# A change to a kernel

A Trainium2 kernel in Tile for eight cores. Each change is traced through the code before it is run; then its result is given, and at the end why.

## The inputs

From the reference program:

~~~python
D_MODEL = 1024
BATCH = 1
SEQ = 256
DEPTH = 2
N_EVEN = (DEPTH + 1) // 2
N_ODD = DEPTH // 2
EPS = 1e-6
GRID_W = 64
MEM_LEN = 256
MEM_HEADS = 4
MEM_HEAD_DIM = 64
MEM_WIDTH = MEM_HEADS * MEM_HEAD_DIM
NA_HEADS = 12
NA_HEAD_DIM = 64
NA_WIDTH = NA_HEADS * NA_HEAD_DIM
NA_WIN_ROWS = 8
NA_WIN_COLS = 16
NA_QBLOCK = 16
NA_BAND = 32
GLA_HEADS = 4
GLA_DK = 96
GLA_DV = 192
GLA_KW = GLA_HEADS * GLA_DK
GLA_VW = GLA_HEADS * GLA_DV
GLA_GATE_RANK = 16
GLA_GATE_NORM = 16.0
GLA_CHUNK = 64
D_FF = 2816
N_EXPERTS = 8
TOP_K = 2
D_FF_EXPERT = 3584
MOE_BLOCK = 256
MIX_WIDTH = NA_WIDTH + MEM_WIDTH
EVEN_IN = 3 * NA_WIDTH + MEM_WIDTH
ODD_IN = 2 * GLA_KW + 2 * GLA_VW + 2 * GLA_GATE_RANK + MEM_WIDTH
kernel_name = "hybrid_natten_gla_moe_encoder"
_drawn_inputs = setup_float32
def setup_float32(seed: int = 0) -> dict:
    key = jax.random.key(0)
    ks = iter(jax.random.split(key, 32))
    D = D_MODEL
    def nrm(shape, scale):
        return scale * jax.random.normal(next(ks), shape, jnp.float32)
    def gain(shape):
        return 1.0 + nrm(shape, 0.02)
    return {
        "x": nrm((BATCH, SEQ, D), 1.0),
        "mem": nrm((BATCH, MEM_LEN, D), 1.0),
        "even_norm1": gain((N_EVEN, D)),
        "even_w_in": nrm((N_EVEN, D, EVEN_IN), D ** -0.5),
        "even_rpb": nrm((N_EVEN, NA_HEADS, 2 * NA_WIN_ROWS - 1, 2 * NA_WIN_COLS - 1), 0.2),
        "even_w_out": nrm((N_EVEN, MIX_WIDTH, D), MIX_WIDTH ** -0.5),
        "even_norm2": gain((N_EVEN, D)),
        "even_w_gate": nrm((N_EVEN, D, D_FF), D ** -0.5),
        "even_w_up": nrm((N_EVEN, D, D_FF), D ** -0.5),
        "even_w_down": nrm((N_EVEN, D_FF, D), D_FF ** -0.5),
        "odd_norm1": gain((N_ODD, D)),
        "odd_w_in": nrm((N_ODD, D, ODD_IN), D ** -0.5),
        "odd_w_gk_fwd": nrm((N_ODD, GLA_GATE_RANK, GLA_KW), GLA_GATE_RANK ** -0.5),
        "odd_b_gk_fwd": nrm((N_ODD, GLA_KW), 0.1),
        "odd_w_gk_bwd": nrm((N_ODD, GLA_GATE_RANK, GLA_KW), GLA_GATE_RANK ** -0.5),
        "odd_b_gk_bwd": nrm((N_ODD, GLA_KW), 0.1),
        "odd_g_norm": gain((N_ODD, GLA_DV)),
        "odd_w_out": nrm((N_ODD, MIX_WIDTH, D), MIX_WIDTH ** -0.5),
        "odd_norm2": gain((N_ODD, D)),
        "odd_w_router": nrm((N_ODD, D, N_EXPERTS), D ** -0.5),
        "odd_w_gate": nrm((N_ODD, N_EXPERTS, D, D_FF_EXPERT), D ** -0.5),
        "odd_w_up": nrm((N_ODD, N_EXPERTS, D, D_FF_EXPERT), D ** -0.5),
        "odd_w_down": nrm((N_ODD, N_EXPERTS, D_FF_EXPERT, D), D_FF_EXPERT ** -0.5),
        "mem_norm": gain((D,)),
        "w_mem_kv": nrm((D, 2 * MEM_WIDTH), D ** -0.5),
        "final_norm": gain((D,)),
    }
def setup_float32(seed=0):
    import zlib
    import numpy as np
    out = dict(_drawn_inputs(seed))
    spreads = {}
    factors = {'even_norm1': 2.964,
     'odd_b_gk_fwd': 17.678,
     'mem_norm': 8.0,
     'final_norm': 21.973,
     'even_norm2': 5.982,
     'odd_w_gk_fwd': 7.024,
     'odd_w_gk_bwd': 8.0,
     'odd_b_gk_bwd': 8.0,
     'odd_g_norm': 59.508,
     'odd_norm2': 8.0,
     'odd_norm1': 2.762}
    for name, (base, spread) in spreads.items():
        noise = np.random.default_rng([zlib.crc32(name.encode()), seed]).standard_normal(out[name].shape)
        drawn = base * np.exp(spread * noise) if base else spread * noise
        out[name] = __import__('jax').numpy.asarray(drawn.astype(out[name].dtype))
    for name, factor in factors.items():
        out[name] = (out[name] * factor).astype(out[name].dtype)
    return out
def setup_inputs():
    return {k: jnp.asarray(v).astype(jnp.bfloat16) for k, v in setup_float32(0).items()}
~~~

## The kernel

This version passes the check below. Parts that the changes do not touch are left out, as marked.

~~~python
from concourse import mybir
import concourse.bass as bass
import numpy as np
A = mybir.AluOpType
F = mybir.ActivationFunctionType
AX = mybir.AxisListType
bf = mybir.dt.bfloat16
f32 = mybir.dt.float32
i32 = mybir.dt.int32
hp = mybir.dt.float16
ALL = ("core_a", "core_b", "hbm")
# ... lines 12 to 18 stand in the diff
        "odd_w_up": (None, ALL, None, None),
        "odd_w_down": (None, ALL, None, None),
# ... lines 21 to 26 left out
def _const_table():
    p = np.arange(128)
    c64 = p // 64
    row, col = p[:, None], p[None, :]
    ident = np.eye(128)
# ... lines 32 to 36 left out
    first, second = (p < 64)[None, :], (p >= 64)[None, :]
# ... lines 38 to 49 left out
def kernel(tc, ins, outs):
    nc = tc.nc
    V, S, T, G, SP = nc.vector, nc.scalar, nc.tensor, nc.gpsimd, nc.sync
# ... lines 53 to 55 left out
    ds = bass.ds
# ... lines 57 to 59 left out
    ordered = contextlib.ExitStack()
    with es:
        P = es.enter_context(tc.sbuf_pool(name="persist", bufs=1))
        pp = es.enter_context(tc.psum_pool(name="ps", bufs=1))
        def bank(dt=f32):
            n = 512 if dt == f32 else 1024
            return pp.tile([128, n], dt, name="b", tag="b", bufs=8)
        wg = P.tile([128, 8, 3584], bf, name="wg")
        wu = P.tile([128, 8, 3584], bf, name="wu")
        cst = P.tile([128, table.shape[1]], bf, name="cst")
        C = {k: cst[:, a:b] for k, (a, b) in offs.items()}
        ident = C["ident"]
        identh = P.tile([128, 128], hp, name="identh")
        idf = P.tile([128, 128], f32, name="idf")
# ... lines 74 to 76 left out
        iota = P.tile([128, 256], bf, name="iota")
# ... lines 78 to 83 left out
        EXP_LN, EXP_TANH = "natural_log_exp_and_others", "exp_and_others"
        def small(n, name, dt=f32):
            return P.tile([128, n], dt, name=name)
        def rsqrt(ss, n, mul, name, keep=False):
            x = small(n, name + "x")
            y = small(n, name + "y")
            V.tensor_scalar(x[:], ss, mul, EPS, op0=A.mult, op1=A.add)
            G.tensor_tensor(y[:], x[:], mhalf[:, 0:n], op=A.pow)
            return x if keep else None, y
        mhalf = small(2, "mhalf")
        G.memset(mhalf[:], -0.5)
        def rsqrt_act(ss, mul, name):
            x, y = small(2, name + "x"), small(2, name + "y")
            S.activation(x[:], ss, F.Ln, bias=epsc[:], scale=mul)
            S.activation(y[:], x[:], F.Exp, scale=-0.5)
            return y
        def exchange(dst, src, pattern, kind="repeat", then=()):
            with tc.collective(replica_groups=GROUPS, shared_outs=[dst], sems=1) as cc:
                (recv,) = cc.sems
                inc = cc.remote_dma_broadcast_einops(dst, src, remote_sem=recv, **{kind: pattern})
                for d in then:
                    tc.keep_in_program_order(G.memset(d, 0.0))
                cc.wait_inc(recv, inc, acquire=[dst])
        wgs = ins["odd_w_gate"][0, 0].rearrange("(k p) n -> p k n", p=128)
        wus = ins["odd_w_up"][0, 0].rearrange("(k p) n -> p k n", p=128)
# ... lines 109 to 115 stand in the diff
            for d, s_ in chunks[:n]:
                SP.dma_start(out=d, in_=s_)
            del chunks[:n]
        Ectx = contextlib.ExitStack()
        E = Ectx.enter_context(tc.sbuf_pool(name="early", bufs=1))
        E1ctx = contextlib.ExitStack()
        E1 = E1ctx.enter_context(tc.sbuf_pool(name="stage1", bufs=1))
        ordered.enter_context(tc.manual_schedule(engines={ET.PE, ET.DVE, ET.Activation, ET.SP}))
        x = ins["x"]
        mem = ins["mem"]
        x_sb = E1.tile([128, 2, 1024], bf, name="x_sb")
        SP.dma_start(out=x_sb[:, 0, :], in_=x[0, 0:128, :])
        SP.dma_start(out=x_sb[:, 1, :], in_=x[0, 128:256, :])
        SP.dma_start(out=cst[:, 0:320], in_=ctab[:, 0:320])
        mem_sb = E1.tile([128, 2, 1024], bf, name="mem_sb")
        SP.dma_start(out=mem_sb[:], in_=mem[0].rearrange("(t p) d -> p t d", p=128))
        pid = SP.partition_id()
        jj = SP.snap(pid // 2)
        hf = SP.snap(pid % 2)
        pidv = V.partition_id()
# ... lines 136 to 144 stand in the diff
        wkv = E1.tile([128, 8, 128], bf, name="wkv")
# ... lines 146 to 164 stand in the diff
        wo1 = E.tile([128, 4, 2, 128], bf, name="wo1")
        w_o = ins["even_w_out"][0]
        SP.dma_start(out=wo1[:, :, 0, :], in_=w_o[0:768, :].rearrange("(j r) n -> r j n", j=4)[0:128])
        SP.dma_start(out=wo1[0:64, :, 1, :], in_=w_o[0:768, :].rearrange("(j r) n -> r j n", j=4)[128:192])
        SP.dma_start(out=wo1[64:128, :, 1, :], in_=w_o[768:1024, :].rearrange("(j r) n -> r j n", j=4))
        wgu = E.tile([128, 8, 704], bf, name="wgu")
        SP.dma_start(out=wgu[:, :, 0:352], in_=ins["even_w_gate"][0].rearrange("(k p) n -> p k n", p=128))
        SP.dma_start(out=wgu[:, :, 352:704], in_=ins["even_w_up"][0].rearrange("(k p) n -> p k n", p=128))
        wd = E.tile([128, 3, 1024], bf, name="wd")
        wdv = ins["even_w_down"][0]
        def load_down():
# ... lines 176 to 190 stand in the diff
        G.memset(wgk[96:128, :], 0.0)
        bgk = E.tile([128, 192], bf, name="bgk")
        gnb = E.tile([128, 96], bf, name="gnb")
        wo2 = E.tile([128, 8, 128], bf, name="wo2")
        w_o2 = ins["odd_w_out"][0]
        wr = P.tile([128, 8], bf, name="wr")
        g4own = P.tile([128, 1], bf, name="g4own")
        gfin = P.tile([128, 128], bf, name="gfin")
        def load_odd2():
            SP.dma_start(out=wgk[96:112, 0:96], in_=ins["odd_w_gk_fwd"][0][:, ds(jj * 96, 96)])
            SP.dma_start(out=wgk[112:128, 96:192], in_=ins["odd_w_gk_bwd"][0][:, ds(jj * 96, 96)])
            SP.dma_start(out=bgk[:, 0:96], in_=ins["odd_b_gk_fwd"][0, ds(jj * 96, 96)].partition_broadcast(128))
            SP.dma_start(out=bgk[:, 96:192], in_=ins["odd_b_gk_bwd"][0, ds(jj * 96, 96)].partition_broadcast(128))
            SP.dma_start(out=gnb[:], in_=ins["odd_g_norm"][0, ds(hf * 96, 96)].partition_broadcast(128))
            SP.dma_start(out=wo2[0:96], in_=w_o2[0:768, :].rearrange("(r p) n -> p r n", p=96))
            SP.dma_start(out=wo2[96:128], in_=w_o2[768:1024, :].rearrange("(r p) n -> p r n", p=32))
            SP.dma_start(out=wr[:], in_=ins["odd_w_router"][0][ds(pid * 128, 128), :])
            SP.dma_start(out=g4own[:], in_=ins["odd_norm2"][0, ds(pid * 128, 128)].unsqueeze(1))
            SP.dma_start(out=gfin[:], in_=ins["final_norm"][ds(pid * 128, 128)].partition_broadcast(128))
        zz = E.tile([128, 512], bf, name="zz")
        G.memset(zz[:], 0.0)
        def warm(n):
            b = bank()
            for _ in range(n):
                T.matmul(b[:], zz[:, 0:128], zz[:], start=True, stop=True)
        warm(6)
        pg = bank(bf)
        gT = P.tile([128, 40], f32, name="gT")
        T.transpose(pg[:, 0:40], graw[:], ident[0:40, 0:40])
        sx, smm = small(2, "sx"), small(2, "smm")
        ux = E1.tile([128, 2, 1024], hp, name="ux")
        um = E1.tile([128, 2, 1024], hp, name="um")
        S.activation(ux[:, 0, :], x_sb[:, 0, :], F.Square, accum_out=sx[:, 0:1])
        V.tensor_copy(identh[:], ident)
        V.scalar_tensor_tensor(ux[:, 1, :], x_sb[:, 1, :], 1.0, x_sb[:, 1, :], op0=A.mult, op1=A.mult, accum_out=sx[:, 1:2])
        rx = rsqrt_act(sx[:], 1.0 / 1024, "rx")
        for t in range(2):
            S.activation(um[:, t, :], mem_sb[:, t, :], F.Square, accum_out=smm[:, t:t + 1])
        rm = rsqrt_act(smm[:], 1.0 / 1024, "rm")
# ... lines 230 to 232 left out
        def transposed(u, gcol, name):
            uT = E1.tile([128, 8, 256], hp, name=name)
            for g in range(4):
                b = bank(hp)
                for t in range(2):
                    for k in range(2):
                        o = k * 256 + t * 128
                        T.transpose(b[:, o:o + 128], u[:, t, (2 * g + k) * 128:(2 * g + k + 1) * 128], identh[:])
                if g % 2 == 0:
                    V.tensor_tensor(uT[:, 2 * g:2 * g + 2, :], b[:, 0:512].rearrange("p (k f) -> p k f", k=2),
                                    gT[:, gcol + 2 * g:gcol + 2 * g + 2].unsqueeze(2).to_broadcast([128, 2, 256]), op=A.mult)
                else:
                    for k in range(2):
                        S.activation(uT[:, 2 * g + k, :], b[:, k * 256:(k + 1) * 256], F.Copy, scale=gT[:, gcol + 2 * g + k:gcol + 2 * g + k + 1])
            return uT
# ... lines 248 to 289 stand in the diff
            V.reciprocal(rc[:, u:u + 1], sm[:, u:u + 1])
            V.tensor_scalar(Pm[:, u, :], Pm[:, u, :], rc[:, u:u + 1], None, op0=A.mult)
# ... lines 292 to 318 stand in the diff
            for kt in range(2):
                o = (u % 2) * 256 + kt * 128
                T.transpose(ptr[u // 2][:, o:o + 128], Pm[:, u, kt * 128:(kt + 1) * 128], identh[:])
            if u % 2:
                (S.copy, V.tensor_copy)[u // 2](PT[:, u - 1:u + 1].rearrange("p u a b -> p (u a b)"), ptr[u // 2][:, 0:512])
        po = bank()
        for u in range(4):
            lo, ti = LO[u], TI[u]
            for kt in range(2):
                lhs = v1[:, kt, u * 64:(u + 1) * 64] if u < 3 else vm[:, kt, :]
# ... lines 329 to 335 left out
        wguh, wih = (w[:].bitcast(hp) for w in (wgu, wi))
# ... lines 337 to 359 left out
        E2 = E2ctx.enter_context(tc.sbuf_pool(name="stage2", bufs=1, reuse_waits="tile"))
# ... lines 361 to 375 left out
        _, r2 = rsqrt(bst2[:, 0:2], 2, 1.0 / 1024, "r2")
# ... lines 377 to 381 left out
            T.matmul(put[1][:, 0:352], ev2[:, k, 128:256], wguh[:, k, 352:704], start=k == 0, stop=k == 7)
        r2h, r2c = small(2, "r2h"), small(2, "r2c")
# ... lines 384 to 404 stand in the diff
            for f in range(2):
                for i in range(3):
# ... lines 407 to 412 stand in the diff
        warm(7)
        h2 = P.tile([128, 256], f32, name="h2")
        h2b = E2.tile([128, 256], hp, name="h2b")
        pd = bank()
        for r in range(8):
            T.matmul(pd[:, 0:256], identh[:], rcv1[:, r, :], start=r == 0, stop=r == 7)
# ... lines 419 to 426 stand in the diff
            T.matmul(pkz[:, 0:256], wih[:, k, 0:128], ev4[:, k, :], start=k == 0, stop=k == 7)
        zT = E2.tile([128, 256], hp, name="zT")
        kT2 = E2.tile([96, 256], hp, name="kT2")
        qT2 = E2.tile([96, 256], hp, name="qT2")
        bst = stat_T(ev4, "r3")
# ... lines 432 to 435 left out
        r3 = rsqrt_act(bst[:, 0:2], 1.0 / 1024, "r3")
        ex3 = small(2, "ex3")
# ... lines 438 to 447 stand in the diff
            V.scalar_tensor_tensor(z[:, t, :], pz2[:, t * 192:(t + 1) * 192], r3[:, t:t + 1], bgk[:], op0=A.mult, op1=A.add)
            S.activation(az[:, t, :], z[:, t, :], F.Abs)
        S.activation(az[:], az[:], F.Exp, scale=-1.0)
        S.activation(az[:], az[:], F.Ln, bias=1.0)
# ... lines 452 to 478 stand in the diff
        pF = [bank(), bank()]
# ... lines 480 to 485 stand in the diff
                T.matmul(pB[:, t * 96:(t + 1) * 96], ev4[:, k, t * 128:(t + 1) * 128], wih[:, k, 288:384], start=k == 0, stop=k == 7)
        ep, em = [], []
        for d in range(2):
            a = E2.tile([96, 512], bf, name="ep%d" % d)
            b = E2.tile([96, 256], bf, name="em%d" % d)
            S.activation(a[:], pF[d][0:96, :], F.Exp)
# ... lines 492 to 500 stand in the diff
            m = V.tensor_tensor
            m(a[:, 128:384], a[:, 128:384], qT2[:], op=A.mult)
            m(a[:, 0:128], a[:, 0:128], (kT2, qT2)[d][:, 0:128], op=A.mult)
            m(b[:], b[:], kT2[:], op=A.mult)
            m(a[:, 384:512], a[:, 384:512], (qT2, kT2)[d][:, 128:256], op=A.mult)
# ... lines 506 to 513 left out
            if d == 0:
# ... lines 515 to 525 stand in the diff
        for a_ in range(2):
            V.tensor_tensor(AT[:, a_ * 384:a_ * 384 + 128], pX[:, a_ * 384:a_ * 384 + 128], C["fwd"], op=A.mult)
        V.tensor_tensor(YT[:], pY[:, 0:128].rearrange("p (a b) -> p a b", a=2), C["below"].unsqueeze(1).to_broadcast([128, 2, 64]), op=A.mult)
        pt = bank(hp)
        for t in range(2):
            for kt in range(2):
                T.transpose(pt[:, t * 256 + kt * 128:t * 256 + (kt + 1) * 128], P2[:, t, kt * 128:(kt + 1) * 128], identh[:])
# ... lines 533 to 552 left out
        S.activation(xo2[:], xo2[:], F.Ln)
        S.activation(ro[:], xo2[:], F.Exp, scale=-0.5)
        mix2 = E2.tile([128, 2, 128], bf, name="mix2")
# ... lines 556 to 558 left out
        for t in range(2):
            V.scalar_tensor_tensor(mix2[:, t, 0:96], po2[:, ds(hfv * 96 + t * 192, 96)], ro[:, t:t + 1], gg[:, t, :], op0=A.mult, op1=A.mult)
            T.transpose(pm[:, t * 128:(t + 1) * 128], mix2[:, t, :], ident)
# ... lines 562 to 570 stand in the diff
        pT3 = bank()
        for c in range(8):
            T.matmul(pT3[:, 0:256], wo2[:, c, :], ev5[:, c, :], start=c == 0, stop=c == 7)
        h3T = P.tile([128, 256], f32, name="h3T", tag="hA")
        V.tensor_tensor(h3T[:], pT3[:, 0:256], h2[:], op=A.add)
        ph3 = bank()
        for t in range(2):
            T.transpose(ph3[:, t * 128:(t + 1) * 128], h3T[:, t * 128:(t + 1) * 128], idf[:])
        h3 = P.tile([128, 2, 128], f32, name="h3")
        PAY = 128 + 18
        pay = P.tile([128, PAY], f32, name="pay")
# ... lines 582 to 589 left out
        V.tensor_copy(pay[:, 128:PAY], plg[:, 0:18])
        V.tensor_copy(h3[:].rearrange("p a b -> p (a b)"), ph3[:, 0:256])
        junk3 = P.tile([128, 128], bf, name="junk3")
        E2ctx.close()
        Ectx.close()
        Lp = es.enter_context(tc.sbuf_pool(name="late", bufs=1, reuse_waits="tile"))
        ev6 = Lp.tile([128, 8, PAY], f32, name="ev6", tag="ev6")
        exchange(ev6[:], pay[:], "R p f -> S p R f", then=gate_of(len(chunks)))
        load_chunks(len(chunks))
# ... lines 599 to 605 stand in the diff
        m8 = small(16, "m8")
        le = small(2, "le")
        mv = m8[:].rearrange("p (t e) -> p t e", t=2)
        for t in range(2):
            V.max(m8[:, t * 8:(t + 1) * 8], fs[:, t * 8:(t + 1) * 8])
        V.tensor_copy(le[:].unsqueeze(2), fs[:, 0:16].rearrange("p (t e) -> p t e", t=2)[:, :, ds(pidv, 1)])
# ... lines 612 to 616 left out
        T.matmul(pps[:, 1:2], SU, selb[:, 1:2], start=True, stop=False)
# ... lines 618 to 624 stand in the diff
        V.tensor_scalar(pos[:], pps[:, 0:2], 16.0, None, op0=A.mult)
# ... lines 626 to 639 stand in the diff
            V.tensor_tensor(ed[:, 0:2], ed[:, 0:2], r4[:], op=A.mult)
            V.tensor_tensor(ed[:, 2:4], ed[:, 2:4], r4[:], op=A.mult)
            S.activation(ed[:], ed[:], F.Exp)
            V.tensor_scalar(wt[:], ed[:, 2:4], 1.0, None, op0=A.add)
            V.reciprocal(wt[:], wt[:])
            V.tensor_tensor(wt[:], wt[:], ed[:, 0:2], op=A.mult)
# ... lines 646 to 658 stand in the diff
                for s in range(4):
# ... lines 660 to 734 stand in the diff
        ob = Lp.tile([128, 2, 8, 128], bf, name="ob", tag="ob")
        e8 = ev8[:, :, 0:128].bitcast(bf).rearrange("p r (t f) -> p t r f", t=2)
        out = outs[0]
        V.tensor_scalar(ob[:, 0], e8[:, 0], rF[:, 0:1], None, op0=A.mult)
# ... lines 739 to 741 stand in the diff
~~~

## The check

Each version is built for the chip and then run in the instruction-level simulator with its race detector on. The run must end, and the outputs must be finite and agree with the reference within bounds. A version can fail by a data race, a semaphore race, a deadlock, NaN or inf, wrong values, a read of memory that it has not written, or a refusal by the build. The simulator fills memory that was never written with NaN and refuses most reads of bytes that still belong to an earlier tile. Tile gives a tile its slot at its first write; tiles of one tag take their slots in the order in which the code first writes them, while other ready work may be reordered; a deadlock over slots is found when the kernel is built.

## Change 1, to the kernel above

~~~diff
--- before.py
+++ after.py
@@ -12,7 +12,7 @@
 GROUPS = [list(range(8))]
 EPS = 1e-6
 NB = 80
-OVER = (80, 96)
+OVER = (88, 88)
 def input_shard_spec():
     return {
         "odd_w_gate": (None, ALL, None, None),
@@ -109,7 +109,8 @@
         chunks = []
         for c in range(7):
             for t_, s_ in ((wg, wgs), (wu, wus)):
-                chunks.append((t_[:, :, c * 512:(c + 1) * 512], s_[:, :, c * 512:(c + 1) * 512]))
+                for o in (c * 512, c * 512 + 256):
+                    chunks.append((t_[:, :, o:o + 256], s_[:, :, o:o + 256]))
         def gate_of(n):
             return [d[0:1, 0, 0:1] for d, _ in chunks[:n]]
         def load_chunks(n):
@@ -136,9 +137,9 @@
         hfv = V.snap(pidv % 2)
         pidp = T.partition_id()
         hfp = T.snap(pidp % 2)
-        S.preload_act_table_set(EXP_LN)
         graw = E1.tile([40, 128], bf, name="graw")
         S.dma_start(out=graw[0:8, :], in_=ins["even_norm1"][0].rearrange("(k p) -> k p", p=128))
+        S.preload_act_table_set(EXP_LN)
         S.dma_start(out=graw[32:40, :], in_=ins["mem_norm"].rearrange("(k p) -> k p", p=128))
         for i, n in enumerate(["even_norm2", "odd_norm1", "odd_norm2"]):
             S.dma_start(out=graw[8 + i * 8:16 + i * 8, :], in_=ins[n][0].rearrange("(k p) -> k p", p=128))
@@ -146,19 +147,21 @@
         wmv = ins["w_mem_kv"].rearrange("(k p) n -> p k n", p=128)
         SP.dma_start(out=wkv[:, :, 0:64], in_=wmv[:, :, ds(jj * 64, 64)])
         SP.dma_start(out=wkv[:, :, 64:128], in_=wmv[:, :, ds(jj * 64 + 256, 64)])
-        w1 = wu[:, :, 2816:3584]
+        w1 = wu[:, :, 2752:3584]
         win = ins["even_w_in"][0].rearrange("(k p) n -> p k n", p=128)
         SP.dma_start(out=w1[:, :, 0:256], in_=win[:, :, ds(jj * 192, 256)])
         SP.dma_start(out=w1[:, :, 256:512], in_=win[:, :, ds(jj * 192 + 768, 256)])
+        SP.dma_start(out=w1[:, :, 768:832], in_=win[:, :, ds(jj * 64 + 2304, 64)])
         bias = E1.tile([128, 3, 4, 64], bf, name="bias")
         rpb = ins["even_rpb"]
+        pidg = G.partition_id()
+        jjg, hfg = G.snap(pidg // 2), G.snap(pidg % 2)
         for qr in range(2):
             for a_ in range(4):
-                off = (jj * 45 + 7 - hf * 2 - qr + a_) * 31 - 48
+                off = (jjg * 45 + 7 - hfg * 2 - qr + a_) * 31 - 48
                 src = bass.AP(rpb, off, [[1, 64], [465, 3], [1, 64]])
-                SP.dma_start(out=bias[qr * 64:(qr + 1) * 64, :, a_, :], in_=src)
+                G.dma_start(out=bias[qr * 64:(qr + 1) * 64, :, a_, :], in_=src)
         SP.dma_start(out=w1[:, :, 512:768], in_=win[:, :, ds(jj * 192 + 1536, 256)])
-        SP.dma_start(out=w1[:, :, 192:256], in_=win[:, :, ds(jj * 64 + 2304, 64)])
         SP.dma_start(out=cst[:, 320:], in_=ctab[:, 320:])
         xo = E1.tile([128, 2, 128], bf, name="xo")
         SP.dma_start(out=xo[:], in_=x[0].rearrange("(t p) d -> p t d", p=128)[:, :, ds(pid * 128, 128)])
@@ -176,15 +179,15 @@
             for i in range(3):
                 n = 96 if i == 2 else 128
                 SP.dma_start(out=wd[0:n, i, :], in_=wdv[i * 128:i * 128 + n, :])
-        load_chunks(2)
+        load_chunks(4)
         wi = E.tile([128, 8, 640], bf, name="wi")
         woin = ins["odd_w_in"][0].rearrange("(k p) n -> p k n", p=128)
         def load_odd0():
             SP.dma_start(out=wi[:, :, 96:128], in_=woin[:, :, 2304:2336])
             SP.dma_start(out=wi[:, :, 0:96], in_=woin[:, :, ds(jj * 96 + 384, 96)])
+        def load_odd1():
             SP.dma_start(out=wi[:, :, 128:224], in_=woin[:, :, ds(jj * 96, 96)])
             SP.dma_start(out=wi[:, :, 224:288], in_=woin[:, :, ds(jj * 64 + 2336, 64)])
-        def load_odd1():
             SP.dma_start(out=wi[:, :, 288:384], in_=woin[:, :, ds(pid * 96 + 1536, 96)])
             SP.dma_start(out=wi[:, :, 384:640], in_=woin[:, :, ds(jj * 192 + 768, 256)])
         wgk = E.tile([128, 192], bf, name="wgk")
@@ -248,42 +251,45 @@
         uT = transposed(ux, 0, "uT")
         for t in range(2):
             V.tensor_scalar(um[:, t, :], mem_sb[:, t, :], rm[:, t:t + 1], None, op0=A.mult)
-        qT = E1.tile([128, 2, 128], hp, name="qT")
+        qT = E1.tile([128, 3, 128], hp, name="qT")
         kT = E1.tile([128, 2, 256], hp, name="kT")
         v1 = E1.tile([128, 2, 192], hp, name="v1")
-        kmT = P.tile([128, 256], hp, name="kmT")
+        kmT = P.tile([64, 256], hp, name="kmT")
         vm = P.tile([128, 2, 64], hp, name="vm")
         vmo = P.tile([128, 2, 32], hp, name="vmo")
-        pq, pk, pq2, pk2 = bank(), bank(), bank(), bank()
+        pq, pk, pk2 = bank(), bank(), bank()
         for k in range(8):
             T.matmul(pq[:, 0:128], w1[:, k, 0:128], uT[:, k, ds(hfp * 128, 128)], start=k == 0, stop=k == 7)
         S.activation(qT[:, 0, :], pq[:, 0:128], F.Copy, scale=0.125)
         for k in range(8):
             T.matmul(pk[:, 0:256], w1[:, k, 256:384], uT[:, k, :], start=k == 0, stop=k == 7)
         V.tensor_copy(kT[:, 0, :], pk[:, 0:256])
+        memT = transposed(um, 32, "memT")
+        for k in range(8):
+            T.matmul(pk2[0:64, 0:256], w1[:, k, 384:448], uT[:, k, :], start=k == 0, stop=k == 7)
+        V.tensor_copy(kT[0:64, 1, :], pk2[0:64, 0:256])
         V.tensor_tensor(bias[:].rearrange("p h a k -> p (h a) k"), bias[:].rearrange("p h a k -> p (h a) k"),
                         C["mask"].unsqueeze(1).to_broadcast([128, 12, 64]), op=A.add)
-        for k in range(8):
-            T.matmul(pk2[0:64, 0:256], w1[:, k, 384:448], uT[:, k, :], start=k == 0, stop=k == 7)
-        V.tensor_copy(kT[0:64, 1, :], pk2[0:64, 0:256])
-        for k in range(8):
-            T.matmul(pq2[:, 0:128], w1[:, k, 128:256], uT[:, k, ds(hfp * 128, 128)], start=k == 0, stop=k == 7)
-        S.activation(qT[:, 1, :], pq2[:, 0:128], F.Copy, scale=0.125)
-        sc = [bank(), bank()]
+        pq2 = bank()
+        for h in range(2):
+            for k in range(8):
+                T.matmul(pq2[0:64, h * 128:(h + 1) * 128], w1[:, k, (128, 768)[h]:(192, 832)[h]], uT[:, k, ds(hfp * 128, 128)], start=k == 0, stop=k == 7)
+        S.activation(qT[0:64, 1:3, :], pq2[0:64, 0:256].rearrange("p (a f) -> p a f", a=2), F.Copy, scale=0.125)
+        sc = [bank(), bank(), bank()]
         def score(u):
             lo, ti = LO[u], TI[u]
-            o = sc[u % 2][:, (u // 2) * 256:(u // 2) * 256 + 256]
+            o = sc[(0, 1, 0, 2)[u]][:, (0, 0, 256, 0)[u]:(256, 256, 512, 256)[u]]
             if u < 3:
                 T.matmul(o, C["anti"], bias[:, u].rearrange("p a k -> p (a k)"), start=True, stop=False)
                 T.matmul(o, qT[lo:lo + 64, ti, :], kT[lo:lo + 64, ti, :], start=False, stop=True)
             else:
-                T.matmul(o, qT[64:128, 1, :], kmT[64:128, :], start=True, stop=True)
+                T.matmul(o, qT[0:64, 2, :], kmT[:], start=True, stop=True)
         LO, TI = (0, 64, 0, 64), (0, 0, 1, 1)
         nmx, sm, rc = small(4, "nmx"), small(4, "sm"), small(4, "rc")
         Pm = E1.tile([128, 4, 256], hp, name="Pm")
         PT = E1.tile([128, 4, 2, 128], hp, name="PT")
         def soft(u):
-            s_ = sc[u % 2][:, (u // 2) * 256:(u // 2) * 256 + 256]
+            s_ = sc[(0, 1, 0, 2)[u]][:, (0, 0, 256, 0)[u]:(256, 256, 512, 256)[u]]
             V.tensor_reduce(nmx[:, u:u + 1], s_, axis=AX.X, op=A.max, negate=True)
             S.activation(Pm[:, u, :], s_, F.Exp, bias=nmx[:, u:u + 1], scale=1.0, accum_out=sm[:, u:u + 1])
         def norm_p(u):
@@ -292,27 +298,26 @@
         score(0)
         score(1)
         score(2)
+        pkm = bank()
+        for k in range(8):
+            T.matmul(pkm[0:64, 0:256], wkv[:, k, 0:64], memT[:, k, :], start=k == 0, stop=k == 7)
         soft(0)
+        V.tensor_copy(kmT[:], pkm[0:64, 0:256])
         soft(1)
+        score(3)
         soft(2)
-        memT = transposed(um, 32, "memT")
+        soft(3)
         pv = bank()
         for t in range(2):
             for k in range(8):
                 T.matmul(pv[:, t * 192:(t + 1) * 192], uT[:, k, t * 128:(t + 1) * 128], w1[:, k, 512:704], start=k == 0, stop=k == 7)
-        pkm = bank()
-        for k in range(8):
-            T.matmul(pkm[64:128, 0:256], wkv[:, k, 0:64], memT[:, k, :], start=k == 0, stop=k == 7)
-        V.tensor_copy(kmT[64:128, :], pkm[64:128, 0:256])
-        score(3)
-        soft(3)
         pvm = bank()
         for t in range(2):
             for k in range(8):
                 T.matmul(pvm[:, t * 64:(t + 1) * 64], memT[:, k, t * 128:(t + 1) * 128], wkv[:, k, 64:128], start=k == 0, stop=k == 7)
         S.activation(v1[:].rearrange("p a b -> p (a b)"), pv[:, 0:384], F.Copy)
         S.copy(vm[:].rearrange("p a b -> p (a b)"), pvm[:, 0:128])
-        G.tensor_copy(vmo[:], vm[:, :, ds(G.snap(G.partition_id() % 2) * 32, 32)])
+        G.tensor_copy(vmo[:], vm[:, :, ds(hfg * 32, 32)])
         ptr = [bank(hp), bank(hp)]
         for u in range(4):
             norm_p(u)
@@ -384,21 +389,27 @@
         V.tensor_scalar(r2h[:], r2[:], 0.5, None, op0=A.mult)
         V.tensor_tensor(r2c[:], r2h[:], r2[:], op=A.mult)
         hT = E2.tile([128, 3, 256], hp, name="hT")
+        ths, hids = [], []
         for t in range(2):
             th = E2.tile([128, 352], f32, name="th", tag="th", bufs=2)
             hid = E2.tile([128, 352], hp, name="hid", tag="hid", bufs=2)
             S.activation(th[:], pgt[t][:, 0:352], F.Tanh, scale=r2h[:, t:t + 1])
             V.scalar_tensor_tensor(th[:], th[:], 1.0, pgt[t][:, 0:352], op0=A.add, op1=A.mult)
             V.scalar_tensor_tensor(hid[:], put[t][:, 0:352], r2c[:, t:t + 1], th[:], op0=A.mult, op1=A.mult)
+            hids.append(hid)
+        for t in range(2):
+            hid = hids[t]
             b = bank(hp)
-            T.transpose(b[:, 0:128], hid[:, 0:128], identh[:])
-            T.transpose(b[:, 128:256], hid[:, 128:256], identh[:])
-            T.transpose(b[0:96, 256:384], hid[:, 256:352], identh[:])
-            V.tensor_copy(hT[:, 0:2, t * 128:(t + 1) * 128], b[:, 0:256].rearrange("p (a f) -> p a f", a=2))
-            S.copy(hT[0:96, 2, t * 128:(t + 1) * 128], b[0:96, 256:384])
-        for k in range(8):
-            V.tensor_scalar(wih[:, k, :], wi[:, k, :], gT[:, 16 + k:17 + k], None, op0=A.mult)
-        S.preload_act_table_set(EXP_LN)
+            for i in range(3):
+                n = 96 if i == 2 else 128
+                T.transpose(b[0:n, i * 128:(i + 1) * 128], hid[:, i * 128:i * 128 + n], identh[:])
+            b2 = b[:, 0:384].rearrange("p (a f) -> p a f", a=3)
+            if t == 0:
+                S.copy(hT[:, 0:2, 0:128], b2[:, 0:2])
+                S.copy(hT[0:96, 2, 0:128], b2[0:96, 2])
+            else:
+                V.tensor_copy(hT[:, 0:2, 128:256], b2[:, 0:2])
+                V.tensor_copy(hT[0:96, 2, 128:256], b2[0:96, 2])
         part1 = E2.tile([128, 8, 256], hp, name="part1", tag="big", bufs=2)
         for q in range(4):
             b = bank()
@@ -407,6 +418,9 @@
                     kk = 96 if i == 2 else 128
                     T.matmul(b[:, f * 256:(f + 1) * 256], wd[0:kk, i, (2 * q + f) * 128:(2 * q + f + 1) * 128], hT[0:kk, i, :], start=i == 0, stop=i == 2)
             (S.copy, V.tensor_copy)[q % 2](part1[:, 2 * q:2 * q + 2, :].rearrange("p a b -> p (a b)"), b[:])
+        for k in range(8):
+            V.tensor_scalar(wih[:, k, :], wi[:, k, :], gT[:, 16 + k:17 + k], None, op0=A.mult)
+        S.preload_act_table_set(EXP_LN)
         rcv1 = E2.tile([128, 8, 256], hp, name="rcv1", tag="big", bufs=2)
         exchange(rcv1[:], part1[:], "R p S f -> S p R f", kind="rearrange", then=gate_of(1))
         load_chunks(1)
@@ -419,8 +433,8 @@
         V.tensor_tensor(h2b[:], pd[:, 0:256], h1[:], op=A.add)
         V.tensor_tensor(h2[:], pd[:, 0:256], h1[:], op=A.add)
         ev4 = E.tile([128, 8, 256], hp, name="ev4", tag="ev", bufs=2)
-        exchange(ev4[:], h2b[:], "R p f -> S p R f", then=gate_of(4))
-        load_chunks(4)
+        exchange(ev4[:], h2b[:], "R p f -> S p R f", then=gate_of(9))
+        load_chunks(9)
         warm(7)
         pkz = bank()
         for k in range(8):
@@ -438,10 +452,14 @@
         V.tensor_copy(kT2[:], pkz[0:96, 0:256])
         pqm = bank()
         for k in range(8):
-            T.matmul(pqm[64:128, 0:256], wih[:, k, 224:288], ev4[:, k, :], start=k == 0, stop=k == 7)
+            T.matmul(pqm[0:64, 0:256], wih[:, k, 224:288], ev4[:, k, :], start=k == 0, stop=k == 7)
         pq3 = bank()
         for k in range(8):
             T.matmul(pq3[0:96, 0:256], wih[:, k, 128:224], ev4[:, k, :], start=k == 0, stop=k == 7)
+        pv2 = bank()
+        for t in range(2):
+            for k in range(8):
+                T.matmul(pv2[:, t * 192:(t + 1) * 192], ev4[:, k, t * 128:(t + 1) * 128], wih[:, k, 384:576], start=k == 0, stop=k == 7)
         z = E2.tile([128, 2, 192], f32, name="z")
         az = E2.tile([128, 2, 192], f32, name="az")
         for t in range(2):
@@ -452,27 +470,15 @@
         r3s, r3q = small(2, "r3s"), small(2, "r3q")
         G.tensor_tensor(r3s[:], r3[:], r3[:], op=A.mult)
         G.tensor_scalar(r3q[:], r3[:], 0.125, None, op0=A.mult)
-        qmT = E2.tile([128, 256], hp, name="qmT")
-        V.tensor_copy(qmT[64:128, :], pqm[64:128, 0:256])
+        qmT = E2.tile([64, 256], hp, name="qmT")
+        V.tensor_copy(qmT[:], pqm[0:64, 0:256])
         nm2, sm2, rc2 = small(2, "nm2"), small(2, "sm2"), small(2, "rc2")
         P2 = E2.tile([128, 2, 256], hp, name="P2")
         PT2 = E2.tile([128, 2, 256], hp, name="PT2")
-        s2 = bank()
-        for t in range(2):
-            T.matmul(s2[:, t * 256:(t + 1) * 256], qmT[64:128, t * 128:(t + 1) * 128], kmT[64:128, :], start=True, stop=True)
-        V.tensor_reduce(nm2[:], s2[:].rearrange("p (t k) -> p t k", t=2), axis=AX.X, op=A.max, negate=True)
-        V.tensor_tensor(nm2[:], nm2[:], r3q[:], op=A.mult)
+        V.tensor_scalar(qT2[:], pq3[0:96, 0:256], 96.0 ** -0.5, None, op0=A.mult)
         lg = E2.tile([128, 2, 192], hp, name="lg")
         for t in range(2):
             V.scalar_tensor_tensor(lg[:, t, :], z[:, t, :], 0.0, az[:, t, :], op0=A.min, op1=A.subtract)
-        for t in range(2):
-            S.activation(P2[:, t, :], s2[:, t * 256:(t + 1) * 256], F.Exp, bias=nm2[:, t:t + 1], scale=r3q[:, t:t + 1], accum_out=sm2[:, t:t + 1])
-        V.tensor_scalar(qT2[:], pq3[0:96, 0:256], 96.0 ** -0.5, None, op0=A.mult)
-        V.tensor_scalar(ex3[:], bst[:, 0:2], EPS / 1024, EPS * EPS, op0=A.mult, op1=A.add)
-        pv2 = bank()
-        for t in range(2):
-            for k in range(8):
-                T.matmul(pv2[:, t * 192:(t + 1) * 192], ev4[:, k, t * 128:(t + 1) * 128], wih[:, k, 384:576], start=k == 0, stop=k == 7)
         tg = E2.tile([128, 2, 96], f32, name="tg")
         sg = E2.tile([128, 2, 96], f32, name="sg")
         gg = E2.tile([128, 2, 96], f32, name="gg")
@@ -480,6 +486,12 @@
         for d, tri in enumerate((C["tf"], C["tb"])):
             for t in range(2):
                 T.matmul(pF[d][0:96, t * 256:(t + 1) * 256], lg[:, t, d * 96:(d + 1) * 96], tri[:, t * 128:t * 128 + 256], start=True, stop=True)
+        s2 = bank()
+        for t in range(2):
+            T.matmul(s2[:, t * 256:(t + 1) * 256], qmT[:, t * 128:(t + 1) * 128], kmT[:], start=True, stop=True)
+        V.tensor_reduce(nm2[:], s2[:].rearrange("p (t k) -> p t k", t=2), axis=AX.X, op=A.max, negate=True)
+        V.tensor_tensor(nm2[:], nm2[:], r3q[:], op=A.mult)
+        V.tensor_scalar(ex3[:], bst[:, 0:2], EPS / 1024, EPS * EPS, op0=A.mult, op1=A.add)
         pB = bank()
         for t in range(2):
             for k in range(8):
@@ -492,9 +504,9 @@
             S.activation(b[:], pF[d][0:96, 128:384], F.Exp, scale=-1.0)
             ep.append(a)
             em.append(b)
+        for t in range(2):
+            S.activation(P2[:, t, :], s2[:, t * 256:(t + 1) * 256], F.Exp, bias=nm2[:, t:t + 1], scale=r3q[:, t:t + 1], accum_out=sm2[:, t:t + 1])
         v2 = E2.tile([128, 2, 192], hp, name="v2")
-        for t in range(2):
-            S.activation(v2[:, t, :], pv2[:, t * 192:(t + 1) * 192], F.Copy, scale=r3s[:, t:t + 1])
         pX, pY = bank(), bank()
         for d in range(2):
             a, b = ep[d], em[d]
@@ -515,11 +527,13 @@
                 T.matmul(pX[:, 128:256], a[:, 0:128], a[:, 384:512], start=True, stop=True)
             else:
                 T.matmul(pX[:, 256:384], a[:, 384:512], a[:, 0:128], start=True, stop=True)
+        for t in range(2):
+            V.tensor_scalar(sg[:, t, :], pB[:, t * 96:(t + 1) * 96], r3[:, t:t + 1], -80.0, op0=A.mult, op1=A.max)
+        for t in range(2):
+            V.tensor_scalar(v2[:, t, :], pv2[:, t * 192:(t + 1) * 192], r3s[:, t:t + 1], None, op0=A.mult)
         AT = E2.tile([128, 768], bf, name="AT")
         YT = E2.tile([128, 2, 64], bf, name="YT")
         S.copy(AT[:, 128:384], pX[:, 128:384])
-        for t in range(2):
-            V.tensor_scalar(sg[:, t, :], pB[:, t * 96:(t + 1) * 96], r3[:, t:t + 1], -80.0, op0=A.mult, op1=A.max)
         S.activation(tg[:], sg[:], F.Exp, scale=-1.0)
         S.activation(tg[:], tg[:], F.Ln, bias=1.0)
         S.activation(tg[:], tg[:], F.Exp, scale=-1.0)
@@ -562,9 +576,8 @@
         mixT = E2.tile([128, 256], bf, name="mixT")
         V.tensor_copy(mixT[:], pm[:, 0:256])
         ev5 = E.tile([128, 8, 256], bf, name="ev5", tag="ev", bufs=2)
-        exchange(ev5[:], mixT[:], "R p f -> S p R f", then=gate_of(1))
-        load_chunks(1)
-        S.preload_act_table_set(EXP_TANH)
+        exchange(ev5[:], mixT[:], "R p f -> S p R f", then=gate_of(3))
+        load_chunks(3)
         wrs = P.tile([128, 8], f32, name="wrs")
         V.tensor_scalar(wrs[:], wr[:], g4own[:], None, op0=A.mult)
         warm(7)
@@ -599,7 +612,8 @@
         wdn = [Lp.tile([128, 4, 1024], bf, name="wdn%d" % c) for c in range(7)]
         wds = ins["odd_w_down"][0, 0].rearrange("(m p) n -> p m n", p=128)
         for c in range(7):
-            SP.dma_start(out=wdn[c][:], in_=wds[:, c * 4:(c + 1) * 4, :])
+            for o in (0, 2):
+                SP.dma_start(out=wdn[c][:, o:o + 2, :], in_=wds[:, c * 4 + o:c * 4 + o + 2, :])
         fs = small(18, "fs")
         V.tensor_reduce(fs[:], ev6[:, :, 128:PAY].rearrange("p r f -> p f r"), axis=AX.X, op=A.add)
         hv = ev6[:, :, 0:128].bitcast(hp).rearrange("p r (t f) -> p t r f", t=2)
@@ -618,7 +632,8 @@
         T.matmul(pps[:, 1:2], ones16[:], selb[:, 0:1], start=False, stop=True)
         T.matmul(pps[:, 2:3], ones16[:], selb[:, 0:1], start=True, stop=False)
         T.matmul(pps[:, 2:3], ones16[:], selb[:, 1:2], start=False, stop=True)
-        _, r4 = rsqrt(fs[:, 16:18], 2, 1.0 / 1024, "r4")
+        r4 = rsqrt_act(fs[:, 16:18], 1.0 / 1024, "r4")
+        S.preload_act_table_set(EXP_TANH)
         sel = small(2, "sel")
         V.tensor_copy(sel[:], selb[:])
         pos = small(2, "pos")
@@ -626,14 +641,17 @@
         selr = small(2, "selr")
         V.tensor_tensor(selr[:], sel[:], r4[:], op=A.mult)
         Gm = Lp.tile([128, 2, 256], hp, name="Gm")
-        for t in range(2):
-            V.tensor_scalar(Gm[:, t, :], iota[:], pos[:, t:t + 1], selr[:, t:t + 1], op0=A.is_equal, op1=A.mult)
+        def gather_onehot(o, n):
+            for t in range(2):
+                V.tensor_scalar(Gm[:, t, o:o + n], iota[:, o:o + n], pos[:, t:t + 1], selr[:, t:t + 1], op0=A.is_equal, op1=A.mult)
+        gather_onehot(0, NB)
         cnt = small(1, "cnt", i32)
         ed = small(4, "ed")
         wt = small(2, "wt")
         Gw = Lp.tile([128, 2, 256], bf, name="Gw")
         def routing_weight():
             V.tensor_scalar(cnt[:], pps[:, 2:3], 16.0, None, op0=A.mult)
+            gather_onehot(NB, 256 - NB)
             V.tensor_tensor(ed[:, 0:2], le[:], mv[:, :, 0], op=A.subtract)
             V.tensor_tensor(ed[:, 2:4], mv[:, :, 1], mv[:, :, 0], op=A.subtract)
             V.tensor_scalar(ed[:], ed[:], 0.0, None, op0=A.min)
@@ -646,13 +664,14 @@
             V.tensor_tensor(wt[:], wt[:], sel[:], op=A.mult)
             for t in range(2):
                 V.tensor_scalar(Gw[:, t, :], iota[:], pos[:, t:t + 1], wt[:, t:t + 1], op0=A.is_equal, op1=A.mult)
-        part = Lp.tile([128, 2, 8, 128], bf, name="part", tag="ob")
-        XT = Lp.tile([128, 8, 96], bf, name="XT")
-        hidE = Lp.tile([128, 28, 96], bf, name="hidE", tag="hidE")
-        yT = Lp.tile([128, 8, 96], bf, name="yT")
-        y = Lp.tile([96, 1024], bf, name="y")
-        GwT = Lp.tile([96, 256], bf, name="GwT")
-        def expert_pass(o, n, first):
+        over = Lp.tile([128, 2, 1024], bf, name="over")
+        G.memset(over[:], 0.0)
+        XT = Lp.tile([128, 8, 88], bf, name="XT", tag="XT")
+        hidE = Lp.tile([128, 28, 88], bf, name="hidE", tag="hidE")
+        yT = Lp.tile([128, 8, 88], bf, name="yT")
+        y = Lp.tile([88, 1024], bf, name="y")
+        GwT = Lp.tile([88, 256], bf, name="GwT")
+        def gather(o, n, XT):
             for h in range(2):
                 b = bank()
                 bv = b[:, 0:4 * n].rearrange("p (s c) -> p s c", s=4)
@@ -660,75 +679,98 @@
                     for t in range(2):
                         T.matmul(bv[:, s, :], hv[:, t, h * 4 + s, :], Gm[:, t, o:o + n], start=t == 0, stop=t == 1)
                 V.tensor_tensor(XT[:, h * 4:(h + 1) * 4, 0:n], bv, gT[:, 24 + h * 4:28 + h * 4].unsqueeze(2).to_broadcast([128, 4, n]), op=A.mult)
-            if first:
-                routing_weight()
-            for c in range(7):
-                bg, bu = bank(), bank()
-                gv = bg[:, 0:4 * n].rearrange("p (s c) -> p s c", s=4)
-                uv = bu[:, 0:4 * n].rearrange("p (s c) -> p s c", s=4)
+        def gate_up(n, c, XT, hidE):
+            bg, bu = bank(), bank()
+            gv = bg[:, 0:4 * n].rearrange("p (s c) -> p s c", s=4)
+            uv = bu[:, 0:4 * n].rearrange("p (s c) -> p s c", s=4)
+            for w, v_ in ((wg, gv), (wu, uv)):
                 for m in range(4):
                     col = (c * 4 + m) * 128
                     for k in range(8):
-                        T.matmul(gv[:, m, :], wg[:, k, col:col + 128], XT[:, k, 0:n], start=k == 0, stop=k == 7)
-                for m in range(4):
-                    col = (c * 4 + m) * 128
-                    for k in range(8):
-                        T.matmul(uv[:, m, :], wu[:, k, col:col + 128], XT[:, k, 0:n], start=k == 0, stop=k == 7)
-                th = Lp.tile([128, 4, 96], f32, name="the", tag="the", bufs=2)
-                S.activation(th[:, :, 0:n], gv, F.Tanh, scale=0.5)
-                V.scalar_tensor_tensor(th[:, :, 0:n], th[:, :, 0:n], 1.0, gv, op0=A.add, op1=A.mult)
-                V.scalar_tensor_tensor(hidE[:, c * 4:(c + 1) * 4, 0:n], uv, 0.5, th[:, :, 0:n], op0=A.mult, op1=A.mult)
+                        T.matmul(v_[:, m, :], w[:, k, col:col + 128], XT[:, k, 0:n], start=k == 0, stop=k == 7)
+            th = Lp.tile([128, 4, 88], f32, name="the", tag="the", bufs=2)
+            S.activation(th[:, :, 0:n], gv, F.Tanh, scale=0.5)
+            V.scalar_tensor_tensor(th[:, :, 0:n], th[:, :, 0:n], 1.0, gv, op0=A.add, op1=A.mult)
+            V.scalar_tensor_tensor(hidE[:, c * 4:(c + 1) * 4, 0:n], uv, 0.5, th[:, :, 0:n], op0=A.mult, op1=A.mult)
+        def scatter_T(o, n, GwT):
             pgw = bank(bf)
             for t in range(2):
                 T.transpose(pgw[0:n, t * 128:(t + 1) * 128], Gw[:, t, o:o + n], ident)
             S.copy(GwT[0:n, :], pgw[0:n, 0:256])
+        def down(n, c, bd, hidE):
+            for q in range(2):
+                for f in range(8):
+                    bv = bd[f // 4][:, (f % 4) * n:(f % 4 + 1) * n]
+                    for m in (2 * q, 2 * q + 1):
+                        T.matmul(bv, wdn[c][:, m, f * 128:(f + 1) * 128], hidE[:, c * 4 + m, 0:n],
+                                 start=c == 0 and m == 0 and f % 4 == 0, stop=c == 6 and m == 3 and f % 4 == 3)
+        def half_T(n, bd, h, yT, y, ev):
+            ev[0](yT[:, h * 4:(h + 1) * 4, 0:n], bd[h][:, 0:4 * n].rearrange("p (s c) -> p s c", s=4))
+            py = bank(bf)
+            for s in range(4):
+                T.transpose(py[0:n, s * 128:(s + 1) * 128], yT[:, h * 4 + s, 0:n], ident)
+            ev[1](y[0:n, h * 512:(h + 1) * 512], py[0:n, 0:512])
+        def over_pass(o, n):
+            X2 = Lp.tile([128, 8, 88], bf, name="X2", tag="XT")
+            h2_ = Lp.tile([128, 28, 88], bf, name="hidO", tag="ob")
+            gather(o, n, X2)
+            for c in range(7):
+                gate_up(n, c, X2, h2_)
+            scatter_T(o, n, GwT)
             bd = [bank(), bank()]
             for c in range(7):
-                for f in range(8):
-                    bv = bd[f // 4][:, (f % 4) * n:(f % 4 + 1) * n]
-                    for m in range(4):
-                        T.matmul(bv, wdn[c][:, m, f * 128:(f + 1) * 128], hidE[:, c * 4 + m, 0:n],
-                                 start=c == 0 and m == 0 and f % 4 == 0, stop=c == 6 and m == 3 and f % 4 == 3)
+                down(n, c, bd, h2_)
             for h in range(2):
-                py = bank(bf)
-                for g in range(2):
-                    e = V.tensor_copy if g else S.copy
-                    f0 = h * 4 + g * 2
-                    e(yT[:, f0:f0 + 2, 0:n], bd[h][:, 2 * g * n:2 * (g + 1) * n].rearrange("p (s c) -> p s c", s=2))
-                    for s in range(2):
-                        T.transpose(py[0:n, (2 * g + s) * 128:(2 * g + s + 1) * 128], yT[:, f0 + s, 0:n], ident)
-                V.tensor_copy(y[0:n, h * 512:h * 512 + 256], py[0:n, 0:256])
-                S.copy(y[0:n, h * 512 + 256:h * 512 + 512], py[0:n, 256:512])
+                half_T(n, bd, h, yT, y, (V.tensor_copy, S.copy))
                 for t in range(2):
                     b = bank()
+                    dst = over[:, t, h * 512:(h + 1) * 512]
                     T.matmul(b[:], GwT[0:n, t * 128:(t + 1) * 128], y[0:n, h * 512:(h + 1) * 512], start=True, stop=True)
-                    dst = part[:, t, h * 4:(h + 1) * 4, :].rearrange("p a b -> p (a b)")
-                    if first:
-                        (S.copy if t else V.tensor_copy)(dst, b[:])
-                    else:
-                        V.tensor_tensor(dst, b[:], dst, op=A.add)
-        expert_pass(0, NB, True)
-        ordered.close()
+                    V.tensor_tensor(dst, b[:], dst, op=A.add)
+        gather(0, NB, XT)
+        routing_weight()
+        for c in range(7):
+            gate_up(NB, c, XT, hidE)
         cv = nc.values_load(cnt[0:1, 0:1], min_val=0, max_val=256)
         with tc.If(cv > NB, preferred_fallthrough_block=False):
-            expert_pass(NB, OVER[0], False)
+            over_pass(NB, OVER[0])
             with tc.If(cv > NB + OVER[0]):
-                expert_pass(NB + OVER[0], OVER[1], False)
+                over_pass(NB + OVER[0], OVER[1])
         S.preload_act_table_set(EXP_LN)
+        part = Lp.tile([128, 2, 8, 128], bf, name="part", tag="ob")
+        scatter_T(0, NB, GwT)
+        bd = [bank(), bank()]
+        for c in range(6):
+            down(NB, c, bd, hidE)
+        comb = [[bank(), bank()], [bank(), bank()]]
+        for h in range(2):
+            for t in range(2):
+                T.matmul(comb[h][t][:], ident, over[:, t, h * 512:(h + 1) * 512], start=True, stop=False)
+        down(NB, 6, bd, hidE)
+        half_T(NB, bd, 0, yT, y, (V.tensor_copy, S.copy))
+        half_T(NB, bd, 1, yT, y, (V.tensor_copy, V.tensor_copy))
+        for h in range(2):
+            for t in range(2):
+                T.matmul(comb[h][t][:], GwT[0:NB, t * 128:(t + 1) * 128], y[0:NB, h * 512:(h + 1) * 512], start=False, stop=True)
+                dst = part[:, t, h * 4:(h + 1) * 4, :].rearrange("p a b -> p (a b)")
+                (S.copy, V.tensor_copy)[t](dst, comb[h][t][:])
         rcv = Lp.tile([128, 8, 2, 128], bf, name="rcv", tag="hidE")
         exchange(rcv[:], part[:], "R p t S f -> S p R t f", kind="rearrange")
-        p4 = bank()
-        for r in range(8):
-            T.matmul(p4[:, 0:256], ident, rcv[:, r].rearrange("p a b -> p (a b)"), start=r == 0, stop=r == 7)
-        h4 = Lp.tile([128, 2, 128], f32, name="h4")
-        V.tensor_tensor(h4[:].rearrange("p a b -> p (a b)"), p4[:, 0:256], h3[:].rearrange("p a b -> p (a b)"), op=A.add)
-        pay2 = Lp.tile([128, 130], f32, name="pay2")
-        V.tensor_tensor(pay2[:, 0:128].bitcast(bf).rearrange("p (a b) -> p a b", a=2), h4[:], gfin[:].unsqueeze(1).to_broadcast([128, 2, 128]), op=A.mult)
+        h4 = [bank(), bank()]
+        for t in range(2):
+            T.matmul(h4[t][:, 0:128], idf[:], h3[:, t, :], start=True, stop=False)
+        warm(4)
+        for t in range(2):
+            for r in range(8):
+                T.matmul(h4[t][:, 0:128], ident, rcv[:, r, t, :], start=False, stop=r == 7)
+        pay2 = pay[:, 0:130]
+        pb = pay2[:, 0:128].bitcast(bf).rearrange("p (a b) -> p a b", a=2)
         pf2 = pay2[:, 128:130]
         for t in range(2):
-            S.activation(junk3[:], h4[:, t, :], F.Square, accum_out=pf2[:, t:t + 1])
+            V.tensor_tensor(pb[:, t], h4[t][:, 0:128], gfin[:], op=A.mult)
+            S.activation(junk3[:], h4[t][:, 0:128], F.Square, accum_out=pf2[:, t:t + 1])
         ev8 = Lp.tile([128, 8, 130], f32, name="ev8", tag="ev6")
-        exchange(ev8[:], pay2[:], "R p f -> S p R f")
+        exchange(ev8[:], pay2, "R p f -> S p R f")
         fs2 = small(2, "fs2")
         V.tensor_reduce(fs2[:], ev8[:, :, 128:130].rearrange("p r f -> p f r"), axis=AX.X, op=A.add)
         rF = rsqrt_act(fs2[:], 1.0 / 1024, "rF")
@@ -739,3 +781,4 @@
         SP.dma_start(out=out[0, 0:128, :], in_=ob[:, 0].rearrange("p a b -> p (a b)"))
         V.tensor_scalar(ob[:, 1], e8[:, 1], rF[:, 1:2], None, op0=A.mult)
         S.dma_start(out=out[0, 128:256, :], in_=ob[:, 1].rearrange("p a b -> p (a b)"))
+        ordered.close()
~~~

### Trace

1. The hunks in order.
 - `OVER` becomes (88, 88).
 - Weight chunks become 256 columns wide, 28 of them. Load counts are 4, 2, 1, 9, 3, then the rest.
 - `w1` starts at column 2752 of `wu`; the memory query gets columns 768:832. The bias DMAs move to GpSimd.
 - `load_odd0/1` are split elsewhere.
 - Attention: `qT` has three slots, `kmT` has 64 partitions, there are three score banks, and `memT` and score(3) come earlier.
 - MLP: both `hid` tiles are made first, then the transposes; the `wih` scaling comes later.
 - GLA: `pv2` and `s2` move, `v2` goes to DVE, `qmT` has 64 partitions.
 - Router: `r4` on ScalarE, `Gm` in two parts.
 - Expert: split into helpers, new `over`, tags "XT" and "ob", new `comb` banks.
 - Tail: `h4` stays in PSUM, a new `warm(4)`, `pay2` aliases `pay`, and `ordered.close()` comes last.

2. Widths. 80 + 88 + 88 = 256, so the passes cover every slot. The widest PSUM use is 4·88 = 352 fp32, inside a bank of 512. `XT`, `hidE`, `yT`, `y` and `GwT` all hold 88.

3. Chunks. Index 4c and 4c+1 are `wg`, 4c+2 and 4c+3 are `wu`. Loads take 0–3, 4–5, 6, 7–15, 16–18, then 19–27. Does any early load hit `w1`, `wu` 2752:3584? The first overlapping chunk is index 22 (2560:2816), in the last batch, after attention. `gate_of(9)` names the same nine entries that `load_chunks(9)` then takes. No overlap arises early.

4. `w1` has 832 columns, ending at 3584. Columns 128:192 hold head 2's query and 768:832 the memory query; each has a DMA before its read. The old overwrite of 192:256 is gone, and its reader with it.

5. Bias on GpSimd. Smallest offset: jj=0, hf=1, qr=1, a_=0 gives 4·31 − 48 = 76, in range. The DVE mask add reads `bias` as a tracked tile, and `hfg` is defined before `vmo` uses it.

6. Scores. u=0 uses sc[0] 0:256, u=1 sc[1] 0:256, u=2 sc[0] 256:512, u=3 sc[2] 0:256. score(2) with start clears bits in sc[0], but score(0) is complete, and by the Trainium skill's PSUM page only bits are cleared, not data. `pq2` h=1 likewise clears only bits after h=0 ended. u=3 has `qT[0:64, 2, :]` against `kmT[:]`, both from partition 0. PE's score(3) needs the `kmT` copy, which stands on DVE after soft(0) only. Live banks there peak near six.

7. MLP. `hid` has bufs=2 and two are live. Transposes write b[0:128, 0:256] and b[0:96, 256:384]; the copies read exactly those. The `wih` scaling precedes `pkz`.

8. GLA. `pv2` is live until the DVE `v2`; with `bst`, `pF` twice, `s2` and `pB` that makes six before `pX`. ACT finishes both `pF` pairs before P2, and DVE gives `nm2` before the products that need `ep`, so there is no circular wait. Lines 506–513 are left out; whether they read `v2` cannot be seen, though a value product needs `AT`, which is formed later.

9. Router. `r4` is now a tile from `rsqrt_act`, used as `r4[:]`; Ln and Exp come before the table switch. `gather_onehot(0, NB)` covers the first gather; `routing_weight` writes the other columns before any overflow pass.

10. Expert tags. X2 in "XT" follows the last read of `XT` by gate_up(NB, 6). hidO in "ob" precedes `part` and `ob`. `hidE` lives through the If, and `rcv` comes after its last `down`. Across the If no bank is live: `pps` is last read for `cnt`. Afterwards `bd` 2 + `comb` 4 + `py` 2 = 8, which fits, with `pgw` released by its copy.

11. Accumulation. In `down`, c=0 q=0 f=0 m=0 starts bank 0 and f=4 starts bank 1; f=1..3 find bits clear and overwrite; m=2,3 add; c=6, m=3, f=3 and 7 stop. `comb` starts with `over`, zeroed by `G.memset(over[:], 0.0)`, and ends with `y`, one group per bank.

12. Space. Late tiles: wdn 57344, ev6 4672, hidE 4928, over 4096, ob 4928, XT 1408, yT 1408, y 2048, GwT 512, the 2816, Gm 1024, Gw 1024, in all 86208 bytes; with wg and wu 114688 that is 200896. The limit is about 212992, leaving about 12096 for other persistent tiles. Parts of those are left out, so the total cannot be formed. The net growth is about 2.4 KB.

13. Tail. `pay[:, 0:130]` is rewritten after the earlier exchange sent it; it is one tracked tile. h4[t] begins with idf·h3 in fp32 and adds eight bf16 products in its own bank.

14. The new `warm(4)`. It runs `T.matmul(b[:], zz[:, 0:128], zz[:], start=True, stop=True)`. Who owns `zz`? `zz = E.tile([128, 512], bf, name="zz")`, in pool "early". The code runs `Ectx.close()` before `Lp` is opened, and all earlier printed calls, `warm(6)` and `warm(7)`, precede that close. So this call reads a tile of a closed pool.

15. Are its bytes taken over? In E, ahead of `zz`: wo1 2048, wgu 11264, wd 6144, wi 10240, wgk 384, bgk 384, gnb 192, wo2 2048, so `zz` starts near 32.7 KB of a pool of about 42 KB. `Lp` needs 86 KB, of which about 57 KB is `wdn`, and with wg, wu and the persistent tiles little else is free. Its tiles must cover the freed region; in order of writing, `wdn[3]` falls on about 29.2 to 37.4 KB.

16. What follows? A tile's release depends on all its accessors, and `reuse_waits="tile"` makes the late tile on those bytes wait for that release. The accessors now include `warm(4)`. PE is under manual order until the moved `ordered.close()`, so `warm(4)` is issued after every `down` matmul. Those read `wdn`, whose DMA would wait for `zz`. The chain is: `wdn` load waits for the release of `zz`, the release waits for `warm(4)`, and `warm(4)` waits on PE behind matmuls that need `wdn`. The circle closes on every core, whether the overflow branch runs or not.

17. Could the release be fixed at the close instead? Then `warm(4)` would read bytes now holding `wdn`, refusable as another tile's data; the product is discarded, so values would not show it.

18. Weighing. The other hunks close; the space sum is tight but open. The use of `zz` after `Ectx.close()` is met on every schedule. The forecast is a slot deadlock found at the build, with a refused stale read as the next likely form.

Verdict before the run: it deadlocks (chance of passing: 27 in 100).

### Result

The version deadlocked.

~~~text
concourse.bass_interp.DeadlockException: Deadlock detected!
Core 0, ins I-968, BassTilePoolBoundary (release boundary of pool early) from kernel.py::607 deadlocked waiting for instruction I-3405, InstMatmult from kernel.py::218 to complete in instruction I-968
Core 0, ins I-968, BassTilePoolBoundary (release boundary of pool early) from kernel.py::607 deadlocked waiting for instruction I-3406, InstMatmult from kernel.py::218 to complete in instruction I-968
Core 0, ins I-968, BassTilePoolBoundary (release boundary of pool early) from kernel.py::607 deadlocked waiting for instruction I-3477, BassTileRelease from test.py::544 to start in instruction I-968
Core 0, ins I-969, BassTilePoolBoundary (alloc boundary of pool late) from kernel.py::608 deadlocked waiting for instruction I-968, BassTilePoolBoundary (release boundary of pool early) from kernel.py::607 to start in instruction I-969
Core 0, ins I-973, InstRemoteDMABroadcastHostgenTriggerAnt from kernel.py::101 deadlocked waiting for instruction I-969, BassTilePoolBoundary (alloc boundary of pool late) from kernel.py::608 to complete in instruction I-973
Core 0, ins I-975, InstRemoteDMABroadcastHostgenTriggerAnt from kernel.py::103 deadlocked waiting for instruction I-969, BassTilePoolBoundary (alloc boundary of pool late) from kernel.py::608 to complete in instruction I-975
Cor
~~~

## Trying a fix

Step 16 found the circle, and steps 14 and 15 its tile. I-3405 and I-3406 from line 218 are matmuls of `warm`; line 607 is `Ectx.close()`, line 608 the opening of `Lp`. The whole "late" pool waits, hence the sends of lines 101 and 103. The message is cut at "Cor".

~~~diff
--- before.py
+++ after.py
@@ -213,8 +213,8 @@
         zz = E.tile([128, 512], bf, name="zz")
         G.memset(zz[:], 0.0)
-        def warm(n):
+        def warm(n, z=zz):
             b = bank()
             for _ in range(n):
-                T.matmul(b[:], zz[:, 0:128], zz[:], start=True, stop=True)
+                T.matmul(b[:], z[:, 0:128], z[:, 0:512], start=True, stop=True)
         warm(6)
         pg = bank(bf)
@@ -760,5 +760,5 @@
         for t in range(2):
             T.matmul(h4[t][:, 0:128], idf[:], h3[:, t, :], start=True, stop=False)
-        warm(4)
+        warm(4, over[:, 0, 0:512])
         for t in range(2):
             for r in range(8):
~~~

`warm(4, over[:, 0, 0:512])` reads a live late tile that is always written, so no access to "early" remains after its close. It needs no new bytes, whereas moving `zz` to "persist" would add 1024 to the tight sum of step 12. `over` has no later writer, and the product is discarded. The open risk is a fault hidden so far, in the If, the eight banks or the reuse of `pay`; passing is more likely than not. Chance of passing: 70 in 100.

The patched version passed the check.

The run confirms that the late use of `zz` was the fault and that it hid no second one that this check meets on these inputs; it tests no hunk alone, and the patched version was not run on a chip. The patch cures the fault for the check and gives up nothing of the change: `warm(4, over[:, 0, 0:512])` already stands on PE behind the matmuls that read `over`. Keeping `zz` in pool "persist" would also take it out of pool "early", at 1024 more bytes; that was not run, and whether those bytes fit rests on lines left out.

## Why change 1 failed

The rule comes from the message: the release boundary of a pool waits for every instruction that uses its tiles, even one that the code writes after the close, and the alloc boundary of the next pool on its bytes waits for that release. The router's `fs` and `hv` come from `ev6`, a tile of `Lp`, so PE needs that pool long before the tail. Before change 1 every printed `warm` call stood ahead of `Ectx.close()`.

On a chip. The build stops while the instructions are being ordered, so no program exists and nothing reaches a chip.

The trace in hindsight. Steps 14 and 16 decided it. Step 16 is false where "the late tile on those bytes wait for that release": the message shows the alloc boundary of the whole pool "late" waiting for the release boundary of "early", so the overlap of one late tile with `zz` did not decide, and the first printed victims after the two boundaries are the triggers of an `exchange`, not a `wdn` load. Step 2 is false in "The widest PSUM use is 4·88 = 352 fp32": `comb[h][t][:]` is 512 fp32, a full bank. Step 15 guessed at a placement that the message does not need. The result settles step 17's doubt: no stale read was met. The doubts of steps 8 and 12 rested on left-out lines; the patched version, which adds no tile, passed, so the order over `v2` and the space total both hold.

To carry over. When a helper that reads a captured tile gets a new, later call, check that the tile's pool is still open there; here a use after the close held the next pool's allocation while the use itself stood behind work needing that pool.
